# A change to a kernel

A Trainium2 kernel in Tile for eight cores. Each change is traced through the code before it is run; then its result is given, and at the end why.

## The inputs

From the reference program:

~~~python
D_MODEL = 1024
BATCH = 1
SEQ = 256
DEPTH = 1
PLE_DIM = 256
HEAD_DIM = 64
NSA_HEADS = 8
NSA_KV_GROUPS = 2
NSA_GROUP_SIZE = NSA_HEADS // NSA_KV_GROUPS
NSA_CMP_LEN = 32
NSA_CMP_STRIDE = 16
NSA_SLC_BLOCK = 64
NSA_SLC_TOPK = 16
NSA_LOCAL_BLOCKS = 2
NSA_WINDOW = 512
DSA_HEADS = 8
IDX_HEADS = 8
IDX_DIM = 32
DSA_TOPK_MAX = 256
Q_BLOCK = 128
REL_BUCKETS = 32
REL_MAX_EXACT = 16
REL_MAX_DIST = 128
N_EXPERTS = 32
TOP_K = 4
D_FF = 1024
SWIGLU_LIMIT = 7.0
SWIGLU_ALPHA = 1.702
MOE_ROWS = 256
EPS = 1e-6
NEG_INF = -1e30
NSA_W = NSA_HEADS * HEAD_DIM
DSA_W = DSA_HEADS * HEAD_DIM
IN_SPLITS = (NSA_W, 6 * NSA_KV_GROUPS * HEAD_DIM, 3 * NSA_HEADS, DSA_W, DSA_W, DSA_W,
             IDX_HEADS * IDX_DIM, IDX_DIM, IDX_HEADS, D_MODEL, D_MODEL)
D_IN = sum(IN_SPLITS)
kernel_name = "hybrid_nsa_dsa_moe_block"
~~~

The reference program's inputs, by name, type and shape, before any split over the cores:

~~~text
x: bfloat16 [1, 256, 1024]
p: bfloat16 [1, 1, 256, 256]
w_in: bfloat16 [1, 1024, 5184]
g_mix: bfloat16 [1, 1024]
g_q_nsa: bfloat16 [1, 64]
g_k_nsa: bfloat16 [1, 64]
g_q_dsa: bfloat16 [1, 64]
g_k_dsa: bfloat16 [1, 64]
pe_ck: bfloat16 [1, 32, 64]
w_ck1: bfloat16 [1, 32, 64, 64]
w_ck2: bfloat16 [1, 64, 64]
pe_cv: bfloat16 [1, 32, 64]
w_cv1: bfloat16 [1, 32, 64, 64]
w_cv2: bfloat16 [1, 64, 64]
w_branch_a: bfloat16 [1, 512, 1024]
w_branch_b: bfloat16 [1, 512, 1024]
w_out: bfloat16 [1, 1024, 1024]
rel_bias: bfloat16 [32, 16]
g_ffn: bfloat16 [1, 1024]
w_router: bfloat16 [1, 1024, 32]
b_router: bfloat16 [1, 32]
w_e1: bfloat16 [1, 32, 1024, 2048]
b_e1: bfloat16 [1, 32, 2048]
w_e2: bfloat16 [1, 32, 1024, 1024]
b_e2: bfloat16 [1, 32, 1024]
g_ple: bfloat16 [1, 1024]
w_ple: bfloat16 [1, 256, 1024]
w_ple_gate: bfloat16 [1, 1024, 1024]
~~~

## The kernel

This version passes the check below. Parts that the changes do not touch are left out, as marked.

~~~python
import math
import numpy as np
import ml_dtypes
from concourse import mybir
import concourse.bass as bass
BF = mybir.dt.bfloat16
F32 = mybir.dt.float32
HF = mybir.dt.float16
I32 = mybir.dt.int32
ALU = mybir.AluOpType
ACTF = mybir.ActivationFunctionType
AX = mybir.AxisListType
A8 = ("core_a", "core_b", "hbm")
GROUPS = [list(range(8))]
NEG = -1e30
CAP = 64
EPS = 1e-6
# ... lines 18 to 29 left out
def dump(tc, name, ap):
    pass
def _constants():
# ... lines 33 to 37 left out
    oh = np.zeros((33, 512), np.float32)
    oh[bucket, np.arange(512)] = (n >= 0)
    oh[32] = np.where(n < 0, NEG, 0.0)
    iota = np.broadcast_to(np.arange(1, CAP + 1, dtype=np.float32), (128, CAP))
    return iota.astype(ml_dtypes.bfloat16), oh.astype(ml_dtypes.bfloat16)
def kernel(tc, ins, outs):
    nc = tc.nc
    V, S, G, T = nc.vector, nc.scalar, nc.gpsimd, nc.tensor
    out = outs[0]
    pid = nc.partition_id()
    grp = pid // 4
    iota_np, oh_np = _constants()
    iota_d = nc.inline_tensor(iota_np, name="k_iota")
    oh_d = nc.inline_tensor(oh_np, name="k_oh")
# ... lines 52 to 66 stand in the diff
        nc.scalar.dma_start(out=x_sb[:, 1, :], in_=xin[:, 1, :])
        vrow = kp.tile([32, 128], BF, name="vrow")
        V.memset(vrow[:], 0.0)
        nc.scalar.dma_start(out=vrow[0:8, :], in_=ins["g_mix"][0].rearrange("(k p) -> k p", p=128))
        gmx = kp.tile([128, 8], F32, name="gmx")
        vecT = kp.tile([128, 32], F32, name="vecT")
        ones = kp.tile([128, 128], BF, name="ones")
        zero = kp.tile([128, 480], BF, name="zero")
        ident = kp.tile([128, 128], BF, name="ident")
        flip = kp.tile([128, 128], BF, name="flip")
        upper = kp.tile([128, 128], BF, name="upper")
        identh = kp.tile([128, 128], HF, name="identh")
        onesf = kp.tile([128, 128], F32, name="onesf")
        iota = kp.tile([128, CAP], BF, name="iota")
        V.memset(ones[:], 1.0)
        V.memset(zero[:], 0.0)
        V.memset(onesf[:], 1.0)
        def select(dst, src, n, sign, cm, base, op, fill):
            G.affine_select(out=dst, in_=src, pattern=[[sign, n]], compare_op=op, fill=fill, base=base,
                            channel_multiplier=cm)
        select(ident[:], ones[:], 128, -1, 1, 0, ALU.is_equal, 0.0)
        bd = kp.tile([128, 4], F32, name="bd")
        sel32 = kp.tile([128, 32], BF, name="sel32")
        rep32 = kp.tile([32, 4, 32], F32, name="rep32")
        band = kp.tile([32, 224], BF, name="band")
# ... lines 92 to 102 left out
        sc = kp.tile([128, 8], F32, name="sc")
# ... lines 104 to 108 left out
        gq = vecT[:, 24:25]
        gk = vecT[:, 25:26]
# ... lines 111 to 113 left out
        def load_chunk(pool, c):
            if c == 12:
                t = pool.tile([128, 8, 1024], BF, name="wch")
                src = ins["w_ple_gate"][0].rearrange("(k p) c -> p k c", p=128)
            elif c % 3 == 2:
                t = pool.tile([128, 8, 1024], BF, name="wch")
                src = ins["w_e2"][0, c // 3].rearrange("(k p) d -> p k d", p=128)
            else:
                h = c % 3
                t = pool.tile([128, 4, 2048], BF, name="wch")
                src = ins["w_e1"][0, c // 3].rearrange("(k p) f -> p k f", p=128)[:, 4 * h:4 * h + 4]
            part = t.shape[1] // 4
            for q in range(4):
                d = nc.sync.dma_start(out=t[:, q * part:(q + 1) * part], in_=src[:, q * part:(q + 1) * part])
                if len(stream) >= 3:
                    tc.add_manual_dep(d.ins, stream[-3].ins.name,
# ... lines 130 to 135 left out
        p1 = ph1b.__enter__()
        p1b = p1
        ph1a = tc.tile_pool(name="ph1a", bufs=1, side="right")
        p1 = ph1a.__enter__()
        with tc.tile_pool(name="ps1", bufs=1, space=bass.MemoryType.PSUM) as pp:
            def ps_tr(shape, name, dt=HF):
                return pp.tile(shape, dt, name=name, tag="tr", bufs=2)
            def ps_mm(shape, name):
                return pp.tile(shape, F32, name=name, tag="mm", bufs=4)
            def ps_acc(shape, name):
                return pp.tile(shape, F32, name=name, tag="acc", bufs=2)
            def allgather(dst, src):
                with tc.collective(replica_groups=GROUPS, shared_outs=[dst], sems=1) as cc:
                    (recv,) = cc.sems
                    inc = cc.remote_dma_broadcast_einops(dst, src, remote_sem=recv, repeat="R p f -> S p R f")
                    cc.wait_inc(recv, inc, acquire=[dst])
            win = ins["w_in"][0].rearrange("(k p) c -> p k c", p=128)
            wIk = p1.tile([128, 8, 40], BF, name="wIk")
            wIq = p1.tile([128, 8, 256], BF, name="wIq")
            wA = p1.tile([128, 8, 512], BF, name="wA")
            wC = p1.tile([128, 8, 2, 64], BF, name="wC")
            wG = p1.tile([128, 8, 2, 128], BF, name="wG")
            wg3 = p1.tile([128, 8, 3], BF, name="wg3")
            nc.sync.dma_start(out=wIk[:], in_=win[:, :, 3096:3136])
            nc.sync.dma_start(out=wIq[:], in_=win[:, :, 2840:3096])
            oh = p1.tile([33, 512], BF, name="oh")
            rb = p1.tile([33, 2], BF, name="rb")
            V.memset(rb[:], 1.0)
            nc.gpsimd.dma_start(out=rb[0:32, 0:1], in_=ins["rel_bias"][:, bass.ds(pid, 1)])
            nc.gpsimd.dma_start(out=rb[0:32, 1:2], in_=ins["rel_bias"][:, bass.ds(pid + 8, 1)])
            nc.gpsimd.dma_start(out=oh[:], in_=oh_d[:, :])
            nc.gpsimd.dma_start(out=vrow[8:16, :], in_=ins["g_ffn"][0].rearrange("(k p) -> k p", p=128))
            nc.gpsimd.dma_start(out=vrow[16:24, :], in_=ins["g_ple"][0].rearrange("(k p) -> k p", p=128))
            nc.gpsimd.dma_start(out=vrow[24:25, 0:64], in_=ins["g_q_nsa"][0:1, :])
            nc.gpsimd.dma_start(out=vrow[24:25, 64:128], in_=ins["g_q_dsa"][0:1, :])
# ... lines 171 to 199 stand in the diff
            nc.sync.dma_start(out=wO[:], in_=ins["w_out"][0].rearrange("(k p) c -> p k c", p=128))
            wR = p1b.tile([128, 32], BF, name="wR")
            bR = p1b.tile([128, 32], BF, name="bR")
            pt = kp.tile([32, 256], BF, name="pt")
            for c in range(4):
                load_chunk(wmp, c)
            def warm(n, lhs, rhs):
                w = ps_acc([128, 512], "warm")
                for _ in range(n):
                    T.matmul(w[:, :rhs.shape[-1]], lhs, rhs, start=True, stop=True)
            hT = p1.tile([128, 8, 256], HF, name="hT")
            xT = p1.tile([128, 8, 256], BF, name="xT")
            sqj = p1.tile([128, 1024], BF, name="sqj")
            ssx = p1.tile([128, 2], F32, name="ssx")
            msx = p1.tile([128, 2], F32, name="msx")
            rsx = p1.tile([128, 2], F32, name="rsx")
            hrs = p1.tile([128, 2], F32, name="hrs")
            wk = p1.tile([128, 8, 32], F32, name="wk")
            wkh = p1.tile([128, 8, 4, 32], HF, name="wkh")
            wkl = p1.tile([128, 8, 4, 32], HF, name="wkl")
            ho = p1.tile([128, 8, 32], F32, name="ho")
            hoh = p1.tile([128, 8, 32], HF, name="hoh")
            hol = p1.tile([128, 8, 32], HF, name="hol")
            ikh = p1.tile([128, 256], HF, name="ikh")
            ikl = p1.tile([128, 256], HF, name="ikl")
            iq = p1.tile([128, 2, 4, 32], F32, name="iq")
            iqh = p1.tile([128, 2, 4, 32], HF, name="iqh")
            iql = p1.tile([128, 2, 4, 32], HF, name="iql")
            iw = p1.tile([32, 8], F32, name="iw")
            iwm = p1.tile([128, 2, 4], F32, name="iwm")
            iws = p1.tile([128, 2], F32, name="iws")
            selw32 = p1.tile([128, 2, 32], F32, name="selw32")
            rl = p1.tile([128, 2, 256], F32, name="rl")
            rdg = p1.tile([128, 2, 128], F32, name="rdg")
            rbc = p1.tile([128, 256], F32, name="rbc")
# ... lines 235 to 240 stand in the diff
                warm(8, ones[:], zero[:])
                gps = ps_tr([128, 8], "gps", BF)
                T.transpose(gps[:], vrow[0:8, :], ident[0:8, 0:8])
                V.tensor_copy(gmx[:], gps[:])
                V.tensor_copy(rep32[:], ident[0:32, 0:32].unsqueeze(1).to_broadcast([32, 4, 32]))
                for z in range(4):
                    r = slice(32 * z, 32 * z + 32)
                    V.tensor_copy(sel32[r, :], ident[r, r])
                xq = [pp.tile([128, 4, 256], BF, name=f"xq{q}", tag="mm", bufs=4) for q in range(2)]
# ... lines 250 to 255 stand in the diff
                S.copy(wkh[:], wk4)
                V.tensor_tensor(ho[:], xT[:, :, bass.ds(pid * 32, 32)], gb8, ALU.mult)
                V.tensor_copy(hoh[:], ho[:])
                V.tensor_tensor(hol[:], ho[:], hoh[:], ALU.subtract)
                V.tensor_tensor(wkl[:], wk4, wkh[:], ALU.subtract)
                for i in range(2):
                    S.activation(sqj[:], x_sb[:, i, :], ACTF.Square, accum_out=ssx[:, i:i + 1])
                iqps = ps_mm([128, 2, 32], "iqps")
                for b in range(2):
                    for n, hh in enumerate((hoh, hol)):
                        for k in range(8):
                            T.matmul(iqps[:, b, :], wIq[:, k, b * 128:(b + 1) * 128], hh[:, k, :],
                                     start=(n == 0 and k == 0), stop=(n == 1 and k == 7))
                ikps = ps_mm([128, 256], "ikps")
                for k in range(8):
                    T.matmul(ikps[:], wkh[:, k].rearrange("p a b -> p (a b)"), xT[:, k, :], start=(k == 0), stop=False)
                V.tensor_tensor(iq[:], iqps[:].unsqueeze(2).to_broadcast([128, 2, 4, 32]),
                                bd[:].unsqueeze(1).unsqueeze(3).to_broadcast([128, 2, 4, 32]), ALU.mult)
                V.tensor_copy(iqh[:], iq[:])
# ... lines 275 to 293 stand in the diff
                for i in range(2):
                    T.matmul(rbc_ps[:, i * 128:(i + 1) * 128], onesf[:], rdg[:, i, :], start=True, stop=True)
                sps0 = ps_mm([128, 256], "sidx0")
                sps1 = ps_mm([128, 256], "sidx1")
                for b, sp in ((0, sps0), (1, sps1)):
                    for n, (l, r) in enumerate(((iqh, ikh), (iql, ikh), (iqh, ikl))):
                        T.matmul(sp[:], l[:, b].rearrange("p a b -> p (a b)"), r[:], start=(n == 0), stop=(n == 2))
                V.tensor_tensor(iwm[:], iwr[:], bd[:].unsqueeze(1).to_broadcast([128, 2, 4]), ALU.mult)
# ... lines 302 to 499 stand in the diff
            nc.gpsimd.dma_start(out=bR[:], in_=ins["b_router"][0:1, :].partition_broadcast(128))
            nc.gpsimd.dma_start(out=vecb[0:64, :], in_=ins["b_e1"][0].rearrange("e (k p) -> (e k) p", p=128))
            nc.gpsimd.dma_start(out=vecb[64:96, :], in_=ins["b_e2"][0].rearrange("e (k p) -> (e k) p", p=128))
            nc.gpsimd.dma_start(out=iota[:], in_=iota_d[:, :])
            nc.gpsimd.dma_start(out=pt[:], in_=ins["p"][0, 0])
            ph1a.__exit__(None, None, None)
            p1 = p1b
            wlp = late.__enter__()
            for c in range(4, 8):
                load_chunk(wlp, c)
            allgather(all_o[:], mine_o[:])
            bps_ = ps_tr([128, 96], "bps", BF)
            T.transpose(bps_[:], vecb[:], ident[0:96, 0:96])
            V.tensor_copy(bT[:], bps_[:])
            warm(24, identh[:], mine_o[:])
            bps = []
            for j, wt in enumerate((wBa, wBb)):
                ps = ps_mm([128, 256], f"br{j}")
                bps.append(ps)
                for r in range(8):
                    T.matmul(ps[:], wt[:, r, :], all_o[:, r, :], start=(r == 0), stop=(r == 7))
            mrg = p1.tile([128, 2, 256], F32, name="mrg")
            for j in range(2):
                V.scalar_tensor_tensor(mrg[:, j, :], tg[:, j, :], 1.0, bps[j][:], ALU.add, ALU.mult)
            mine_m = kp.tile([128, 256], HF, name="mine_m")
# ... lines 525 to 592 left out
            for i in range(2):
# ... lines 594 to 600 left out
                V.scalar_tensor_tensor(em[:, i, :], ex[:, i, :], 1.0, msk[:, i, :], ALU.mult, ALU.mult,
                                       accum_out=es[:, i:i + 1])
# ... lines 603 to 622 left out
        with tc.tile_pool(name="ph2", bufs=2) as p2:
# ... lines 624 to 626 left out
            with tc.tile_pool(name="ps2", bufs=1, space=bass.MemoryType.PSUM) as pq:
                yT = [pq.tile([128, 2, 256], F32, name=f"yT{b}") for b in range(4)]
                def gather(e):
                    ps = pq.tile([128, 8, CAP], F32, name=f"xg{e}", tag="ab"[e % 2])
# ... lines 631 to 636 left out
                for e in range(4):
# ... lines 638 to 645 left out
                    for k in range(8):
                        for h in range(2):
                            for f in range(8):
                                c0 = h * 1024 + f * 128
# ... lines 650 to 664 left out
                    def bias(c0):
# ... lines 666 to 692 left out
                for b in range(4):
                    dst = yb[:, b // 2, :, 2 * (b % 2):2 * (b % 2) + 2, :].rearrange("p s d t -> p d s t")
                    src = yT[b][:].rearrange("p d (s t) -> p d s t", s=8)
# ... lines 696 to 700 left out
            for hf in range(2):
                ybv = yb[:, hf].rearrange("p s d t -> p s (d t)")
                yov = yown[:, hf].rearrange("p d t -> p (d t)")
                with tc.collective(replica_groups=GROUPS, shared_outs=[yov], shared_ins=[ybv], sems=1) as cc:
                    (recv,) = cc.sems
                    inc = cc.remote_dma_broadcast_einops(yov, ybv, remote_sem=recv, reduce="R p S f -> S p f", op=ALU.add)
                    cc.wait_inc(recv, inc, acquire=[yov], acquire_for_writing=[ybv])
            with tc.tile_pool(name="ps3", bufs=1, space=bass.MemoryType.PSUM) as pr3:
# ... lines 709 to 742 left out
                oT = p2.tile([128, 8, 32], BF, name="oTf", bufs=1)
# ... lines 744 to 757 left out
~~~

## The check

Each version is built for the chip and then run in the instruction-level simulator with its race detector on. The run must end, and the outputs must be finite and agree with the reference within bounds. A version can fail by a data race, a semaphore race, a deadlock, NaN or inf, wrong values, a read of memory that it has not written, or a refusal by the build. The simulator fills memory that was never written with NaN and refuses most reads of bytes that still belong to an earlier tile. Tile gives a tile its slot at its first write; tiles of one tag take their slots in the order in which the code first writes them, while other ready work may be reordered; a deadlock over slots is found when the kernel is built.

## Change 1, to the kernel above

~~~diff
--- before.py
+++ after.py
@@ -52,15 +52,28 @@
     u_d = nc.dram_tensor("k_u", [2, 512], BF)
     with tc.tile_pool(name="keep", bufs=1) as kp, \
          tc.tile_pool(name="wmain", bufs=4) as wmp:
-        def rsqrt(dst, src, pool, shape, tag):
+        def rsqrt_steps(dst, src, pool, shape, tag):
             y = pool.tile(shape, F32, name=f"rsq_y_{tag}", bufs=1)
             a = pool.tile(shape, F32, name=f"rsq_a_{tag}", bufs=1)
-            V.tensor_scalar(a[:].bitcast(I32), src.bitcast(I32), 1, None, ALU.arith_shift_right)
-            V.tensor_scalar(y[:].bitcast(I32), a[:].bitcast(I32), -1.0, float(0x5F3759DF), ALU.mult, ALU.add)
-            for it in range(2):
-                V.tensor_tensor(a[:], y[:], y[:], ALU.mult)
-                V.scalar_tensor_tensor(a[:], a[:], -0.5, src, ALU.mult, ALU.mult)
-                V.scalar_tensor_tensor(dst if it == 1 else y[:], a[:], 1.5, y[:], ALU.add, ALU.mult)
+            steps = [
+                lambda: V.tensor_scalar(a[:].bitcast(I32), src.bitcast(I32), 1, None, ALU.arith_shift_right),
+                lambda: V.tensor_scalar(y[:].bitcast(I32), a[:].bitcast(I32), -1.0, float(0x5F3759DF), ALU.mult, ALU.add),
+            ]
+            for o in (y[:], dst):
+                steps += [
+                    lambda: V.tensor_tensor(a[:], y[:], y[:], ALU.mult),
+                    lambda: V.scalar_tensor_tensor(a[:], a[:], -0.5, src, ALU.mult, ALU.mult),
+                    lambda o=o: V.scalar_tensor_tensor(o, a[:], 1.5, y[:], ALU.add, ALU.mult),
+                ]
+            return steps
+        def rsqrt(*args):
+            for st in rsqrt_steps(*args):
+                st()
+        def interleave(*seqs):
+            for n in range(max(len(q) for q in seqs)):
+                for q in seqs:
+                    if n < len(q):
+                        q[n]()
         x_sb = kp.tile([128, 2, 1024], BF, name="x_sb")
         xin = ins["x"][0].rearrange("(i p) d -> p i d", p=128)
         nc.sync.dma_start(out=x_sb[:, 0, :], in_=xin[:, 0, :])
@@ -171,29 +184,28 @@
             nc.gpsimd.dma_start(out=vrow[25:26, 0:64], in_=ins["g_k_nsa"][0:1, :])
             nc.gpsimd.dma_start(out=vrow[25:26, 64:128], in_=ins["g_k_dsa"][0:1, :])
             nc.gpsimd.dma_start(out=vrow[26:27, :], in_=ins["g_ffn"][0:1, bass.ds(pid * 128, 128)])
-            col = 0
-            for base, dyn in ((0, pid), (1304, pid), (512 + 256, grp), (1816, pid), (512 + 512, grp),
-                              (512 + 384, grp), (512 + 640, grp), (2328, pid)):
-                nc.sync.dma_start(out=wA[:, :, col:col + 64], in_=win[:, :, bass.ds(base + dyn * 64, 64)])
-                col += 64
-            for j in range(2):
-                nc.sync.dma_start(out=wC[:, :, j, :], in_=win[:, :, bass.ds(512 + 128 * j + grp * 64, 64)])
             wck = p1.tile([128, 2, 16, 64], BF, name="wck")
             wc2 = p1.tile([64, 2, 64], BF, name="wc2")
             pe = p1.tile([16, 2, 2, 64], BF, name="pe")
+            def load_a(cols):
+                for col, base, dyn in cols:
+                    nc.sync.dma_start(out=wA[:, :, col:col + 64], in_=win[:, :, bass.ds(base + dyn * 64, 64)])
+            for j in range(2):
+                nc.sync.dma_start(out=wC[:, :, j, :], in_=win[:, :, bass.ds(512 + 128 * j + grp * 64, 64)])
+            load_a(((0, 0, pid), (64, 1304, pid), (128, 512 + 256, grp), (192, 1816, pid), (256, 512 + 512, grp)))
             for j, nm in ((0, "ck"), (1, "cv")):
                 for h in range(2):
                     nc.sync.dma_start(out=wck[64 * h:64 * h + 64, j],
                                       in_=ins["w_%s1" % nm][0, 16 * h:16 * h + 16].rearrange("l d e -> d l e"))
+                nc.gpsimd.dma_start(out=pe[:, j], in_=ins["pe_%s" % nm][0].rearrange("(h l) d -> l h d", h=2))
+            load_a(((320, 512 + 384, grp), (384, 512 + 640, grp), (448, 2328, pid)))
+            for j, nm in ((0, "ck"), (1, "cv")):
                 nc.gpsimd.dma_start(out=wc2[:, j, :], in_=ins["w_%s2" % nm][0])
-                nc.gpsimd.dma_start(out=pe[:, j], in_=ins["pe_%s" % nm][0].rearrange("(h l) d -> l h d", h=2))
             nc.gpsimd.dma_start(out=wg3[:], in_=win[:, :, bass.ds(1280 + pid * 3, 3)])
             for j in range(2):
                 nc.sync.dma_start(out=wG[:, :, j, :], in_=win[:, :, bass.ds(3136 + 1024 * j + pid * 128, 128)])
             wBa = p1b.tile([128, 8, 128], BF, name="wBa")
             wBb = p1b.tile([128, 8, 128], BF, name="wBb")
-            G.memset(wBa[64:128], 0.0)
-            G.memset(wBb[0:64], 0.0)
             nc.sync.dma_start(out=wBa[0:64], in_=ins["w_branch_a"][0].rearrange("(r d) c -> d r c", d=64))
             nc.sync.dma_start(out=wBb[64:128], in_=ins["w_branch_b"][0].rearrange("(r d) c -> d r c", d=64))
             wO = p1b.tile([128, 8, 128], BF, name="wO")
@@ -235,6 +247,51 @@
             acc = p1.tile([32, 256], F32, name="acc")
             gb8 = gmx[:].unsqueeze(2).to_broadcast([128, 8, 32])
             wk4 = wk[:].unsqueeze(2).to_broadcast([128, 8, 4, 32])
+            m8 = p1.tile([32, 8], F32, name="m8")
+            mine_p = kp.tile([32, 256], BF, name="mine_p")
+            pens = p1b.tile([32, 8, 256], BF, name="pens")
+            u_sb = p1.tile([2, 512], BF, name="u_sb")
+            toep = p1.tile([128, 2, 384], BF, name="toep")
+            wCd = p1.tile([128, 8, 2, 2, 64], BF, name="wCd")
+            Z = p1.tile([128, 2, 16, 16], HF, name="Z")
+            vS = p1.tile([128, 2, 128], HF, name="vS")
+            vW = p1.tile([128, 2, 128], HF, name="vW")
+            vD = p1.tile([128, 2, 128], HF, name="vD")
+            vC = p1.tile([128, 128], HF, name="vC")
+            kS = p1.tile([128, 256], HF, name="kS")
+            kW = p1.tile([128, 256], HF, name="kW")
+            kD = p1.tile([128, 256], HF, name="kD")
+            kC = p1.tile([128, 16], HF, name="kC")
+            Pc = p1.tile([128, 2, 128], HF, name="Pc")
+            P = p1.tile([128, 2, 3, 256], HF, name="P")
+            sq = p1.tile([128, 2, 5, 64], F32, name="sq")
+            ssq = p1.tile([128, 2, 5], F32, name="ssq")
+            rq = p1.tile([128, 2, 5], F32, name="rq")
+            qn = p1.tile([128, 2, 5, 64], HF, name="qn")
+            gt3 = p1.tile([128, 2, 3], F32, name="gt3")
+            qT = p1.tile([128, 256], HF, name="qT")
+            hd = p1.tile([64, 2, 15], HF, name="hd")
+            pc = p1.tile([64, 2], F32, name="pc")
+            hu = p1.tile([64, 2, 15], F32, name="hu")
+            ht = p1.tile([64, 2, 15], F32, name="ht")
+            kcf = p1.tile([15, 64], F32, name="kcf")
+            kcq = p1.tile([15, 64], F32, name="kcq")
+            kcs = p1.tile([15, 1], F32, name="kcs")
+            kcr = p1.tile([15, 1], F32, name="kcr")
+            kcn = p1.tile([15, 64], HF, name="kcn")
+            tg = p1b.tile([128, 2, 256], HF, name="tg")
+            tgf = p1.tile([128, 2, 256], F32, name="tgf")
+            sums = p1.tile([128, 2, 4], F32, name="sums")
+            gts = p1.tile([128, 2, 4], F32, name="gts")
+            mx = p1.tile([128, 2, 4], F32, name="mx")
+            rs = p1.tile([128, 2, 4], F32, name="rs")
+            mine_o = kp.tile([128, 256], HF, name="mine_o")
+            V.memset(gts[:], 1.0)
+            G.tensor_copy(wCd[:], wC[:].unsqueeze(3).to_broadcast([128, 8, 2, 2, 64]))
+            for t in (kS, kW, kD, kC, Pc, vS, vW, vD, vC):
+                G.memset(t[:], 0.0)
+            G.memset(wBa[64:128], 0.0)
+            G.memset(wBb[0:64], 0.0)
             EN = mybir.EngineType
             with tc.manual_schedule(engines={EN.PE, EN.DVE, EN.Activation}):
                 S.activation(iws[0:1, 0:1], ones[0:1, 0:1], ACTF.Exp)
@@ -250,6 +307,9 @@
                 for i in range(2):
                     for k in range(8):
                         T.transpose(xq[k // 4][:, k % 4, i * 128:(i + 1) * 128], x_sb[:, i, k * 128:(k + 1) * 128], ident[:])
+                warm(9, ones[:], zero[:])
+                V.tensor_copy(identh[:], ident[:])
+                V.tensor_copy(band[:, 96:128], ident[0:32, 0:32])
                 V.tensor_tensor(wk[:], wIk[:, :, 0:32], gb8, ALU.mult)
                 S.copy(xT[:, 0:4, :], xq[0][:])
                 V.tensor_copy(xT[:, 4:8, :], xq[1][:])
@@ -275,19 +335,30 @@
                 V.tensor_tensor(iql[:], iq[:], iqh[:], ALU.subtract)
                 for k in range(8):
                     T.matmul(ikps[:], wkl[:, k].rearrange("p a b -> p (a b)"), xT[:, k, :], start=False, stop=(k == 7))
-                iwps = ps_mm([32, 8], "iwps")
+                iwps = ps_tr([32, 8], "iwps", F32)
                 for n, hh in enumerate((hoh, hol)):
                     for k in range(8):
                         T.matmul(iwps[:], hh[:, k, :], wIk[:, k, 32:40], start=(n == 0 and k == 0), stop=(n == 1 and k == 7))
+                u_ps = ps_tr([2, 512], "u_ps", F32)
+                T.matmul(u_ps[:], rb[:], oh[:], start=True, stop=True)
                 V.tensor_scalar(msx[:], ssx[:], 1.0 / 1024, EPS, ALU.mult, ALU.add)
-                rsqrt(rsx[:], msx[:], p1, [128, 2], "x")
+                def ht_step(k):
+                    return lambda: V.tensor_scalar(hT[:, k, :], xT[:, k, :], gmx[:, k:k + 1], None, ALU.mult)
+                interleave(rsqrt_steps(rsx[:], msx[:], p1, [128, 2], "x"), [ht_step(k) for k in range(4)])
+                for k in range(4, 8):
+                    S.activation(hT[:, k, :], xT[:, k, :], ACTF.Copy, scale=gmx[:, k:k + 1])
+                for i in range(2):
+                    V.tensor_scalar(rdg[:, i, :], ident[:], rsx[:, i:i + 1], None, ALU.mult)
                 V.tensor_scalar(hrs[:], rsx[:], 0.5, None, ALU.mult)
-                for i in range(2):
-                    V.tensor_scalar(rdg[:, i, :], ident[:], rsx[:, i:i + 1], None, ALU.mult)
                 S.copy(ikh[:], ikps[:])
                 V.tensor_tensor(ikl[:], ikps[:], ikh[:], ALU.subtract)
                 S.copy(iw[:], iwps[:])
-                iwr = ps_mm([128, 2, 4], "iwr")
+                S.copy(u_sb[:], u_ps[:])
+                nc.gpsimd.dma_start(out=u_d[:, :], in_=u_sb[:])
+                for h in range(2):
+                    ud = u_d[:, :]
+                    nc.gpsimd.dma_start(out=toep[:, h, :], in_=bass.AP(ud.tensor, h * 512, [[1, 128], [1, 384]]))
+                iwr = ps_tr([128, 2, 4], "iwr", F32)
                 T.matmul(iwr[:].rearrange("p a b -> p (a b)"), rep32[:].rearrange("p a b -> p (a b)"), iw[:],
                          start=True, stop=True)
                 rbc_ps = ps_mm([128, 256], "rbc_ps")
@@ -302,198 +373,215 @@
                 V.tensor_reduce(iws[:], iwm[:], AX.X, ALU.add)
                 for b in range(2):
                     V.tensor_scalar(selw32[:, b, :], sel32[:], iws[:, b:b + 1], None, ALU.mult)
-                S.copy(rbc[:], rbc_ps[:])
                 S.activation(rl[:, 0, :], sps0[:], ACTF.Relu)
                 V.tensor_scalar(rl[:, 1, :], sps1[:], 0.0, None, ALU.max)
+                S.copy(rbc[:], rbc_ps[:])
                 accp = ps_mm([32, 256], "accp")
                 for b in range(2):
                     T.matmul(accp[:], selw32[:, b, :], rl[:, b, :], start=(b == 0), stop=(b == 1))
-                for k in range(4):
-                    V.tensor_scalar(hT[:, k, :], xT[:, k, :], gmx[:, k:k + 1], None, ALU.mult)
                 V.tensor_tensor(acc[:], accp[:], rbc[0:32, :], ALU.mult)
                 V.tensor_tensor(acc[:], acc[:], cau[:, bass.ds(224 - pid * 32, 256)], ALU.add)
-                for k in range(4, 8):
-                    S.activation(hT[:, k, :], xT[:, k, :], ACTF.Copy, scale=gmx[:, k:k + 1])
-                V.tensor_copy(identh[:], ident[:])
-                V.tensor_copy(band[:, 96:128], ident[0:32, 0:32])
-            m8 = p1.tile([32, 8], F32, name="m8")
-            for it in range(8):
-                V.max(m8[:], acc[:])
-                V.match_replace(acc[:], m8[:], acc[:], -3e38)
-            mine_p = kp.tile([32, 256], BF, name="mine_p")
-            V.tensor_scalar(mine_p[:], acc[:], -2e38, NEG, ALU.is_gt, ALU.mult)
-            pens = p1b.tile([32, 8, 256], BF, name="pens")
-            allgather(pens[:], mine_p[:])
-            vps = ps_tr([128, 32], "vps", BF)
-            T.transpose(vps[:], vrow[:], ident[0:32, 0:32])
-            V.tensor_copy(vecT[:], vps[:])
-            u_ps = ps_mm([2, 512], "u_ps")
-            T.matmul(u_ps[:], rb[:], oh[:], start=True, stop=True)
-            u_sb = p1.tile([2, 512], BF, name="u_sb")
-            V.tensor_copy(u_sb[:], u_ps[:])
-            nc.scalar.dma_start(out=u_d[:, :], in_=u_sb[:])
-            toep = p1.tile([128, 2, 384], BF, name="toep")
-            for h in range(2):
-                ud = u_d[:, :]
-                nc.scalar.dma_start(out=toep[:, h, :],
-                                    in_=bass.AP(ud.tensor, h * 512, [[1, 128], [1, 384]]))
-            vS = p1.tile([128, 2, 128], HF, name="vS")
-            vW = p1.tile([128, 2, 128], HF, name="vW")
-            vD = p1.tile([128, 2, 128], HF, name="vD")
-            vC = p1.tile([128, 128], HF, name="vC")
-            for t in (vS, vW, vD, vC):
-                G.memset(t[:], 0.0)
-            kS = p1.tile([128, 256], HF, name="kS")
-            kW = p1.tile([128, 256], HF, name="kW")
-            kD = p1.tile([128, 256], HF, name="kD")
-            kC = p1.tile([128, 16], HF, name="kC")
-            for t in (kS, kW, kD, kC):
-                G.memset(t[:], 0.0)
-            sq = p1.tile([128, 2, 5, 64], F32, name="sq")
-            ssq = p1.tile([128, 2, 5], F32, name="ssq")
-            rq = p1.tile([128, 2, 5], F32, name="rq")
-            qn = p1.tile([128, 2, 5, 64], HF, name="qn")
-            gt3 = p1.tile([128, 2, 3], F32, name="gt3")
-            V.tensor_scalar(sc[:, 0:1], gq, 0.125, None, ALU.mult)
-            V.tensor_scalar(sc[:, 2:4], msx[:], EPS, None, ALU.mult)
-            aps = []
-            for i in range(2):
-                qs = slice(i * 128, (i + 1) * 128)
-                ps = ps_mm([128, 512], f"a_ps{i}")
-                aps.append(ps)
-                for k in range(8):
-                    T.matmul(ps[:], hT[:, k, qs], wA[:, k, :], start=(k == 0), stop=(k == 7))
-                S.activation(sq[:, i].rearrange("p a b -> p (a b)"), ps[:, 0:320], ACTF.Square)
-                S.activation(vS[:, i, 0:64], ps[:, 320:384], ACTF.Copy, scale=rsx[:, i:i + 1])
-                S.activation(vW[:, i, 0:64], ps[:, 384:448], ACTF.Copy, scale=rsx[:, i:i + 1])
-                S.activation(vD[:, i, 64:128], ps[:, 448:512], ACTF.Copy, scale=rsx[:, i:i + 1])
-                V.tensor_reduce(ssq[:, i], sq[:, i], AX.X, ALU.add)
-                V.tensor_scalar(ssq[:, i], ssq[:, i], 1.0 / 64, sc[:, 2 + i:3 + i], ALU.mult, ALU.add)
-            rsqrt(rq[:], ssq[:], p1, [128, 2, 5], "q")
-            qps = ps_tr([128, 3, 256], "qps")
-            for i in range(2):
-                V.tensor_tensor(qn[:, i], aps[i][:, 0:320].rearrange("p (a b) -> p a b", a=5),
-                                rq[:, i].unsqueeze(2).to_broadcast([128, 5, 64]), ALU.mult)
-            for i in range(2):
-                cs = slice(i * 128, (i + 1) * 128)
-                flat = qn[:, i].rearrange("p a b -> p (a b)")
-                T.transpose(qps[:, 0, cs], flat[:, 0:128], identh[:])
-                T.transpose(qps[:, 1, cs], flat[:, 128:256], identh[:])
-                T.transpose(qps[0:64, 2, cs], flat[:, 256:320], identh[:])
-            qT = p1.tile([128, 256], HF, name="qT")
-            V.tensor_scalar(qT[:], qps[:, 0, :], sc[:, 0:1], None, ALU.mult)
-            S.activation(kS[0:64, :], qps[0:64, 1, :], ACTF.Copy, scale=gk[0:64])
-            S.activation(kD[64:128, :], qps[64:128, 1, :], ACTF.Copy, scale=gk[64:128])
-            S.activation(kW[0:64, :], qps[0:64, 2, :], ACTF.Copy, scale=gk[0:64])
-            for i in range(2):
-                ps = ps_mm([128, 4], f"gt_ps{i}")
-                for k in range(8):
-                    T.matmul(ps[:, 0:3], hT[:, k, i * 128:(i + 1) * 128], wg3[:, k, :], start=(k == 0), stop=(k == 7))
-                S.activation(gt3[:, i, :], ps[:, 0:3], ACTF.Tanh, scale=hrs[:, i:i + 1])
-            pps = ps_tr([128, 2, 16], "pps", BF)
-            Z = p1.tile([128, 2, 16, 16], HF, name="Z")
-            wCd = p1.tile([128, 8, 2, 2, 64], BF, name="wCd")
-            G.tensor_copy(wCd[:], wC[:].unsqueeze(3).to_broadcast([128, 8, 2, 2, 64]))
-            for j in range(2):
-                T.transpose(pps[:, j, :], pe[:, j].rearrange("l h d -> l (h d)"), ident[0:16, 0:16])
-                V.tensor_copy(Z[:, j, :, 15], pps[:, j, :])
-            rv = rbc[:].rearrange("p (c l) -> p l c", l=16)
-            for j in range(2):
-                ps = ps_mm([128, 256], f"c_ps{j}")
-                for k in range(8):
-                    T.matmul(ps[:], wCd[:, k, j].rearrange("p a b -> p (a b)"), hT[:, k, :],
-                             start=(k == 0), stop=(k == 7))
-                zv = ps[:].rearrange("p (c l) -> p l c", l=16)
-                V.tensor_tensor(Z[0:64, j, :, 0:15], zv[0:64, :, 0:15], rv[0:64, :, 0:15], ALU.mult)
-                V.tensor_tensor(Z[64:128, j, :, 0:15], zv[64:128, :, 1:16], rv[64:128, :, 1:16], ALU.mult)
-            hd = p1.tile([64, 2, 16], HF, name="hd")
-            for j in range(2):
-                ps = ps_mm([64, 16], f"h_ps{j}")
-                for l in range(16):
-                    T.matmul(ps[:], wck[:, j, l, :], Z[:, j, l, :], start=(l == 0), stop=(l == 15))
-                pc = p1.tile([64, 1], F32, name=f"pc{j}")
-                hu = p1.tile([64, 15], F32, name=f"hu{j}")
-                ht = p1.tile([64, 15], F32, name=f"ht{j}")
-                V.tensor_copy(pc[:], ps[:, 15:16])
-                V.tensor_scalar(hu[:], ps[:, 0:15], pc[:], None, ALU.add)
-                S.activation(ht[:], hu[:], ACTF.Tanh, scale=0.5)
-                V.scalar_tensor_tensor(hd[:, j, 0:15], ht[:], 1.0, hu[:], ALU.add, ALU.mult)
-            kc_ps = ps_mm([15, 2, 64], "kc_ps")
-            for j in range(2):
-                T.matmul(kc_ps[:, j, :], hd[:, j, 0:15], wc2[:, j, :], start=True, stop=True)
-            kcf = p1.tile([15, 64], F32, name="kcf")
-            kcq = p1.tile([15, 64], F32, name="kcq")
-            kcs = p1.tile([15, 1], F32, name="kcs")
-            kcr = p1.tile([15, 1], F32, name="kcr")
-            kcn = p1.tile([15, 64], HF, name="kcn")
-            V.tensor_scalar(kcf[:], kc_ps[:, 0, :], 0.5, None, ALU.mult)
-            S.mul(vC[0:15, 0:64], kc_ps[:, 1, :], 0.5)
-            V.scalar_tensor_tensor(kcq[:], kcf[:], 1.0, kcf[:], ALU.mult, ALU.mult, accum_out=kcs[:])
-            V.tensor_scalar(kcs[:], kcs[:], 1.0 / 64, EPS, ALU.mult, ALU.add)
-            rsqrt(kcr[:], kcs[:], p1, [15, 1], "kc")
-            V.tensor_scalar(kcn[:], kcf[:], kcr[:], None, ALU.mult)
-            kcps = ps_tr([64, 16], "kcps")
-            T.transpose(kcps[:, 0:15], kcn[:], identh[0:15, 0:15])
-            V.tensor_scalar(kC[0:64, 0:15], kcps[:, 0:15], gk[0:64], None, ALU.mult)
-            dump(tc, "kC", kC)
-            dump(tc, "vC", vC)
-            tg = p1b.tile([128, 2, 256], HF, name="tg")
-            tgf = p1.tile([128, 2, 256], F32, name="tgf")
-            for j in range(2):
-                ps = ps_mm([128, 256], f"g_ps{j}")
-                for k in range(8):
-                    T.matmul(ps[:], wG[:, k, j, :], hT[:, k, :], start=(k == 0), stop=(k == 7))
-                V.tensor_tensor(tgf[:, j, :], ps[:], rbc[:], ALU.mult)
-                S.activation(tg[:, j, :], tgf[:, j, :], ACTF.Tanh, scale=0.5)
-            sums = p1.tile([128, 2, 4], F32, name="sums")
-            gts = p1.tile([128, 2, 4], F32, name="gts")
-            V.memset(gts[:], 1.0)
-            V.tensor_scalar(gts[:, :, 0:3], gt3[:], 0.5, 0.5, ALU.mult, ALU.add)
-            V.memset(gts[0:31, 0, 0:1], 0.0)
-            mx = p1.tile([128, 2, 4], F32, name="mx")
-            rs = p1.tile([128, 2, 4], F32, name="rs")
-            Pc = p1.tile([128, 2, 128], HF, name="Pc")
-            G.memset(Pc[:], 0.0)
-            P = p1.tile([128, 2, 3, 256], HF, name="P")
-            mine_o = kp.tile([128, 256], HF, name="mine_o")
-            for i in range(2):
-                nk = 128 * (i + 1)
-                off = 128 * (1 - i)
-                qs = slice(i * 128, (i + 1) * 128)
-                for b, (kt, hh) in enumerate(((kC, 0), (kS, 0), (kW, 0), (kD, 1))):
-                    sp = ps_mm([128, 256], f"s{i}{b}")
-                    n = 15 if b == 0 else nk
-                    if b == 0:
-                        st = 159 - 128 * i
-                        bias = toep[:, 0, st:st + 16 * 14 + 1:16]
+                def max_step():
+                    V.max(m8[:], acc[:])
+                def rep_step():
+                    V.match_replace(acc[:], m8[:], acc[:], -3e38)
+                topk = [max_step, rep_step] * 8
+                pps = ps_tr([128, 2, 16], "pps", BF)
+                for j in range(2):
+                    T.transpose(pps[:, j, :], pe[:, j].rearrange("l h d -> l (h d)"), ident[0:16, 0:16])
+                rv = rbc[:].rearrange("p (c l) -> p l c", l=16)
+                cps = []
+                for j in range(2):
+                    ps = ps_mm([128, 256], f"c_ps{j}")
+                    cps.append(ps)
+                    for k in range(8):
+                        T.matmul(ps[:], wCd[:, k, j].rearrange("p a b -> p (a b)"), hT[:, k, :], start=(k == 0), stop=(k == 7))
+                aps = []
+                for i in range(2):
+                    ps = ps_mm([128, 320], f"a_ps{i}")
+                    aps.append(ps)
+                    for k in range(8):
+                        T.matmul(ps[:], hT[:, k, i * 128:(i + 1) * 128], wA[:, k, 0:320], start=(k == 0), stop=(k == 7))
+                    S.activation(sq[:, i].rearrange("p a b -> p (a b)"), ps[:], ACTF.Square)
+                for j in range(2):
+                    zv = cps[j][:].rearrange("p (c l) -> p l c", l=16)
+                    interleave(topk[4 * j:4 * j + 4],
+                               [lambda: V.tensor_tensor(Z[0:64, j, :, 0:15], zv[0:64, :, 0:15], rv[0:64, :, 0:15], ALU.mult),
+                                lambda: V.tensor_tensor(Z[64:128, j, :, 0:15], zv[64:128, :, 1:16], rv[64:128, :, 1:16], ALU.mult),
+                                lambda: V.tensor_copy(Z[:, j, :, 15], pps[:, j, :])])
+                vps = ps_tr([128, 32], "vps", BF)
+                T.transpose(vps[:], vrow[:], ident[0:32, 0:32])
+                V.tensor_copy(vecT[:], vps[:])
+                V.tensor_scalar(sc[:, 0:1], gq, 0.125, None, ALU.mult)
+                V.tensor_scalar(sc[:, 2:4], msx[:], EPS, None, ALU.mult)
+                hps = []
+                for j in range(2):
+                    ps = ps_tr([64, 16], f"h_ps{j}", F32)
+                    hps.append(ps)
+                    for l in range(16):
+                        T.matmul(ps[:], wck[:, j, l, :], Z[:, j, l, :], start=(l == 0), stop=(l == 15))
+                V.tensor_reduce(ssq[:, 0], sq[:, 0], AX.X, ALU.add)
+                V.tensor_scalar(ssq[:, 0], ssq[:, 0], 1.0 / 64, sc[:, 2:3], ALU.mult, ALU.add)
+                topk[8]()
+                V.tensor_reduce(ssq[:, 1], sq[:, 1], AX.X, ALU.add)
+                V.tensor_scalar(ssq[:, 1], ssq[:, 1], 1.0 / 64, sc[:, 3:4], ALU.mult, ALU.add)
+                vps_ = []
+                for i in range(2):
+                    ps = ps_mm([128, 192], f"v_ps{i}")
+                    vps_.append(ps)
+                    for k in range(8):
+                        T.matmul(ps[:], hT[:, k, i * 128:(i + 1) * 128], wA[:, k, 320:512], start=(k == 0), stop=(k == 7))
+                cmp1 = []
+                for j in range(2):
+                    cmp1 += [lambda j=j: V.tensor_copy(pc[:, j:j + 1], hps[j][:, 15:16]),
+                             lambda j=j: V.tensor_scalar(hu[:, j], hps[j][:, 0:15], pc[:, j:j + 1], None, ALU.add)]
+                cmp1 += [lambda j=j: V.scalar_tensor_tensor(hd[:, j], ht[:, j], 1.0, hu[:, j], ALU.add, ALU.mult)
+                         for j in range(2)]
+                rqs = rsqrt_steps(rq[:], ssq[:], p1, [128, 2, 5], "q")
+                tk = topk[9:]
+                interleave(rqs[0:6], tk[0:6], cmp1[0:4])
+                for j in range(2):
+                    S.activation(ht[:, j], hu[:, j], ACTF.Tanh, scale=0.5)
+                interleave(rqs[6:8], tk[6:7], cmp1[4:6])
+                V.tensor_scalar(mine_p[:], acc[:], -2e38, NEG, ALU.is_gt, ALU.mult)
+                allgather(pens[:], mine_p[:])
+                kc_ps = ps_tr([15, 2, 64], "kc_ps", F32)
+                for j in range(2):
+                    T.matmul(kc_ps[:, j, :], hd[:, j], wc2[:, j, :], start=True, stop=True)
+                for i in range(2):
+                    V.tensor_tensor(qn[:, i], aps[i][:].rearrange("p (a b) -> p a b", a=5),
+                                    rq[:, i].unsqueeze(2).to_broadcast([128, 5, 64]), ALU.mult)
+                V.tensor_scalar(kcf[:], kc_ps[:, 0, :], 0.5, None, ALU.mult)
+                S.mul(vC[0:15, 0:64], kc_ps[:, 1, :], 0.5)
+                qps = ps_tr([128, 3, 256], "qps")
+                for i in range(2):
+                    cs = slice(i * 128, (i + 1) * 128)
+                    flat = qn[:, i].rearrange("p a b -> p (a b)")
+                    T.transpose(qps[:, 0, cs], flat[:, 0:128], identh[:])
+                    T.transpose(qps[:, 1, cs], flat[:, 128:256], identh[:])
+                    T.transpose(qps[0:64, 2, cs], flat[:, 256:320], identh[:])
+                V.scalar_tensor_tensor(kcq[:], kcf[:], 1.0, kcf[:], ALU.mult, ALU.mult, accum_out=kcs[:])
+                V.tensor_scalar(kcs[:], kcs[:], 1.0 / 64, EPS, ALU.mult, ALU.add)
+                rks = rsqrt_steps(kcr[:], kcs[:], p1, [15, 1], "kc")
+                rks[0]()
+                rks[1]()
+                V.tensor_scalar(qT[:], qps[:, 0, :], sc[:, 0:1], None, ALU.mult)
+                S.activation(kS[0:64, :], qps[0:64, 1, :], ACTF.Copy, scale=gk[0:64])
+                S.activation(kW[0:64, :], qps[0:64, 2, :], ACTF.Copy, scale=gk[0:64])
+                S.activation(kD[64:128, :], qps[64:128, 1, :], ACTF.Copy, scale=gk[64:128])
+                gtp = ps_mm([128, 2, 4], "gtp")
+                for i in range(2):
+                    for k in range(8):
+                        T.matmul(gtp[:, i, 0:3], hT[:, k, i * 128:(i + 1) * 128], wg3[:, k, :], start=(k == 0), stop=(k == 7))
+                for i in range(2):
+                    S.activation(gt3[:, i, :], gtp[:, i, 0:3], ACTF.Tanh, scale=hrs[:, i:i + 1])
+                for i in range(2):
+                    for n, (vt, c0) in enumerate(((vS, 0), (vW, 0), (vD, 64))):
+                        if n < 2:
+                            S.activation(vt[:, i, c0:c0 + 64], vps_[i][:, 64 * n:64 * n + 64], ACTF.Copy, scale=rsx[:, i:i + 1])
+                def scores(ps, i, kt, hh, n, bias, pen=False):
+                    T.matmul(ps, flip[:], bias, start=True, stop=False)
+                    if pen:
+                        for r in range(4):
+                            T.matmul(ps, band[:, 96 - 32 * r:224 - 32 * r], pens[:, 4 * i + r, :n], start=False, stop=False)
+                    T.matmul(ps, qT[:, i * 128:(i + 1) * 128], kt[:, :n], start=False, stop=True)
+                def soft(ps, i, b, dst):
+                    S.activation(dst, ps, ACTF.Exp, bias=mx[:, i, b:b + 1], accum_out=sums[:, i, b:b + 1])
+                def norm(i, b, dst):
+                    V.tensor_scalar(dst, dst, rs[:, i, b:b + 1], gts[:, i, b:b + 1], ALU.mult, ALU.mult)
+                nks = (128, 256)
+                spw = []
+                for i in range(2):
+                    nk, off = nks[i], 128 * (1 - i)
+                    sp = ps_mm([128, 2, nk], f"sw{i}")
+                    spw.append(sp)
+                    for b, kt in ((0, kS), (1, kW)):
+                        scores(sp[:, b, :], i, kt, 0, nk, toep[:, 0, off:off + nk])
+                for i in range(2):
+                    for st in rks[2 + 2 * i:4 + 2 * i]:
+                        st()
+                    V.tensor_reduce(mx[:, i, 0:2], spw[i][:], AX.X, ALU.max, negate=True)
+                    for b in range(2):
+                        soft(spw[i][:, b, :], i, b, P[:, i, b, :nks[i]])
+                for st in rks[6:8]:
+                    st()
+                V.tensor_scalar(kcn[:], kcf[:], kcr[:], None, ALU.mult)
+                kcps = ps_tr([64, 16], "kcps")
+                T.transpose(kcps[:, 0:15], kcn[:], identh[0:15, 0:15])
+                V.tensor_scalar(gts[:, :, 0:2], gt3[:, :, 1:3], 0.5, 0.5, ALU.mult, ALU.add)
+                V.tensor_scalar(gts[:, :, 2:3], gt3[:, :, 0:1], 0.5, 0.5, ALU.mult, ALU.add)
+                V.memset(gts[0:31, 0, 2:3], 0.0)
+                V.tensor_scalar(kC[0:64, 0:15], kcps[:, 0:15], gk[0:64], None, ALU.mult)
+                V.reciprocal(rs[:, 0, 0:2], sums[:, 0, 0:2])
+                for b in range(2):
+                    norm(0, b, P[:, 0, b, :128])
+                spc = ps_mm([128, 2, 16], "spc")
+                for i in range(2):
+                    st = 159 - 128 * i
+                    scores(spc[:, i, 0:15], i, kC, 0, 15, toep[:, 0, st:st + 16 * 14 + 1:16])
+                V.tensor_reduce(mx[:, :, 2:3].rearrange("p a b -> p (a b)"), spc[:, :, 0:15], AX.X, ALU.max, negate=True)
+                for i in range(2):
+                    soft(spc[:, i, 0:15], i, 2, Pc[:, i, 0:15])
+                V.reciprocal(rs[:, 1, 0:2], sums[:, 1, 0:2])
+                for b in range(2):
+                    norm(1, b, P[:, 1, b, :])
+                V.reciprocal(rs[:, :, 2], sums[:, :, 2])
+                for i in range(2):
+                    norm(i, 2, Pc[:, i, 0:15])
+                spd = []
+                for i in range(2):
+                    nk, off = nks[i], 128 * (1 - i)
+                    sp = ps_mm([128, nk], f"sd{i}")
+                    spd.append(sp)
+                    scores(sp[:], i, kD, 1, nk, toep[:, 1, off:off + nk], pen=True)
+                for i in range(2):
+                    S.activation(vD[:, i, 64:128], vps_[i][:, 128:192], ACTF.Copy, scale=rsx[:, i:i + 1])
+                tps, PTs, oTs = [], [], []
+                for i in range(2):
+                    tp = ps_tr([128, 5 + 2 * i, 128], f"tp{i}")
+                    tps.append(tp)
+                    nb = i + 1
+                    for b in range(2):
+                        for kb in range(nb):
+                            T.transpose(tp[:, b * nb + kb, :], P[:, i, b, kb * 128:(kb + 1) * 128], identh[:])
+                    T.transpose(tp[:, 2 * nb, :], Pc[:, i, :], identh[:])
+                for i in range(2):
+                    n0 = 2 * (i + 1) + 1
+                    PT = p1.tile([128, 7, 128], HF, name=f"PT{i}")
+                    PTs.append(PT)
+                    S.copy(PT[:, :n0, :], tps[i][:, :n0, :])
+                    V.reduce_max(mx[:, i, 3:4], spd[i][:], AX.X, negate=True)
+                    soft(spd[i][:], i, 3, P[:, i, 2, :nks[i]])
+                for i in range(2):
+                    V.reciprocal(rs[:, i, 3:4], sums[:, i, 3:4])
+                    norm(i, 3, P[:, i, 2, :nks[i]])
+                for i in range(2):
+                    nb, n0 = i + 1, 2 * (i + 1) + 1
+                    oT = ps_acc([128, 128], f"oT{i}")
+                    oTs.append(oT)
+                    for b, vt in ((0, vS), (1, vW)):
+                        for kb in range(nb):
+                            T.matmul(oT[:], vt[:, kb, :], PTs[i][:, b * nb + kb, :], start=(b == 0 and kb == 0), stop=False)
+                    T.matmul(oT[:], vC[:], PTs[i][:, 2 * nb, :], start=False, stop=False)
+                for i in range(2):
+                    nb, n0 = i + 1, 2 * (i + 1) + 1
+                    for kb in range(nb):
+                        T.transpose(tps[i][:, n0 + kb, :], P[:, i, 2, kb * 128:(kb + 1) * 128], identh[:])
+                    V.tensor_copy(PTs[i][:, n0:n0 + nb, :], tps[i][:, n0:n0 + nb, :])
+                for i in range(2):
+                    nb, n0 = i + 1, 2 * (i + 1) + 1
+                    for kb in range(nb):
+                        T.matmul(oTs[i][:], vD[:, kb, :], PTs[i][:, n0 + kb, :], start=False, stop=(kb == nb - 1))
+                    if i == 0:
+                        S.copy(mine_o[:, 0:128], oTs[i][:])
                     else:
-                        bias = toep[:, hh, off:off + nk]
-                    T.matmul(sp[:, :n], flip[:], bias, start=True, stop=False)
-                    if b == 3:
-                        for r in range(4):
-                            T.matmul(sp[:, :n], band[:, 96 - 32 * r:224 - 32 * r], pens[:, 4 * i + r, :nk],
-                                     start=False, stop=False)
-                    T.matmul(sp[:, :n], qT[:, qs], kt[:, :n], start=False, stop=True)
-                    V.reduce_max(mx[:, i, b:b + 1], sp[:, :n], AX.X, negate=True)
-                    dst = Pc[:, i, 0:15] if b == 0 else P[:, i, b - 1, :nk]
-                    S.activation(dst, sp[:, :n], ACTF.Exp, bias=mx[:, i, b:b + 1], accum_out=sums[:, i, b:b + 1])
-                    V.reciprocal(rs[:, i, b:b + 1], sums[:, i, b:b + 1])
-                    V.tensor_scalar(dst, dst, rs[:, i, b:b + 1], gts[:, i, b:b + 1], ALU.mult, ALU.mult)
-                blocks = [("c", Pc[:, i, :], vC[:])]
-                for b, vt in ((0, vS), (1, vW), (2, vD)):
-                    for kb in range(i + 1):
-                        blocks.append((b, P[:, i, b, kb * 128:(kb + 1) * 128], vt[:, kb, :]))
-                tp = ps_tr([128, 7, 128], f"tp{i}")
-                PT = p1.tile([128, 7, 128], HF, name=f"PT{i}")
-                for n, (_, blk, _) in enumerate(blocks):
-                    T.transpose(tp[:, n, :], blk, identh[:])
-                nb = len(blocks)
-                S.copy(PT[:, :nb // 2, :], tp[:, :nb // 2, :])
-                V.tensor_copy(PT[:, nb // 2:nb, :], tp[:, nb // 2:nb, :])
-                oT = ps_acc([128, 128], f"oT{i}")
-                for n, (_, _, vt) in enumerate(blocks):
-                    T.matmul(oT[:], vt, PT[:, n, :], start=(n == 0), stop=(n == nb - 1))
-                V.tensor_copy(mine_o[:, qs], oT[:])
+                        V.tensor_copy(mine_o[:, 128:256], oTs[i][:])
+                for j in range(2):
+                    ps = ps_mm([128, 256], f"g_ps{j}")
+                    for k in range(8):
+                        T.matmul(ps[:], wG[:, k, j, :], hT[:, k, :], start=(k == 0), stop=(k == 7))
+                    V.tensor_tensor(tgf[:, j, :], ps[:], rbc[:], ALU.mult)
+                    S.activation(tg[:, j, :], tgf[:, j, :], ACTF.Tanh, scale=0.5)
             dump(tc, "mine_o", mine_o)
             all_o = p1b.tile([128, 8, 256], HF, name="all_o")
             nc.gpsimd.dma_start(out=wR[:], in_=ins["w_router"][0])
~~~

### Trace

1. Hunks in order.
 - `rsqrt` becomes `rsqrt_steps`, a list of 8 closures on `a` and `y`, with an `interleave` helper.
 - Loads: the `wA` columns are split into two `load_a` calls; `wC`, `wck` and `pe` are reordered; the memsets of `wBa[64:128]` and `wBb[0:64]` move later.
 - Allocations move ahead of the manual section. `hd` becomes [64,2,15], and `pc`, `hu` and `ht` become shared tiles. The `wCd` copy and the memsets of k, v and Pc move to GpSimd work ahead of the section.
 - `identh` and `band[:,96:128]` are written earlier, after a `warm(9)`.
 - `iwps`, `u_ps` and `iwr` use tag `tr`; the `u_d` and `toep` DMAs move to the gpsimd queue.
 - The whole of attention enters `manual_schedule` for PE, DVE and Activation. Branch order becomes slc, win, cmp, dsa. Tags are `mm` (4), `tr` (2) and `acc` (2).

2. `rsqrt_steps`. Steps 0 and 1 make the seed. The loop `for o in (y[:], dst)` adds three each time, and `lambda o=o` binds the output, so step 4 writes `y` and step 7 writes `dst`. `a`, `y` and `src` do not change within one call. That is the old arithmetic. Uses: "x" runs all 8 against four `ht_step`s; "q" runs 0:6 then 6:8; "kc" runs 0, 1, then 2:4, 4:6, 6:8. Every list is emptied once.

3. Top-k count: `[max_step, rep_step] * 8` is 16 steps. j=0 takes 0..3, j=1 takes 4..7, `topk[8]()` takes one, and `tk` is 9..15: `tk[0:6]` takes 9..14 and `tk[6:7]` takes 15. `mine_p` is computed after step 15. Does a late lambda see the wrong `j` or `zv`? The Z lambdas run inside `interleave` in the same trip; `cmp1` uses `j=j`.

4. Loads. Columns 0, 64, 128, 192, 256 are bases 0, 1304, 768, 1816, 1024; then 320, 384, 448 are 896, 1152, 2328. The old list gave the same columns. The memsets and DMAs of `wBa` and `wBb` touch opposite partition halves, so their order does not matter.

5. `tr`, two slots, in order up to bps: gps, iwps, u_ps, iwr, pps, vps, h_ps0, h_ps1, kc_ps, qps, kcps, tp0, tp1, bps.
 - `iwr` needs a slot: `S.copy(iw...)` frees iwps.
 - `pps` takes u_ps's slot after `S.copy(u_sb...)`; `vps` takes iwr's after `iwm`.
 - h_ps0 and h_ps1 need pps and vps freed. DVE reads pps in the Z interleave and vps in `vecT`, both before anything on DVE that needs h_ps.
 - kc_ps and qps follow `hu` of both j. kcps takes kc_ps's slot after `kcf` and `S.mul(vC...)`. tp0 and tp1 take qps and kcps, read by `qT`, kS, kW, kD and `kC`.
 No cycle appears in this tag.

6. `mm`, four slots. After xq0, xq1, iqps, ikps come rbc_ps, sidx0, sidx1, accp, then c_ps0, c_ps1, a_ps0, a_ps1, each freed by rbc, the two relus and `acc`. v_ps0 and v_ps1 take the c_ps slots after Z. gtp and sw0 take the a_ps slots after `qn`. Could sw1 wait for v_ps0, whose `vD` read comes after the sd scores? Allocation is from the free pool, and gtp is free after the two gt3 Tanh, which precede every `soft` on ACT; sw1 takes gtp's slot. spc and sd0 take sw0's and sw1's slots after the Exps; sd1 takes spc's after `soft(spc...)`. v_ps0 and v_ps1 stay live throughout. The `vD` copies then free them for g_ps0 and g_ps1. The ring closes without a cycle.

7. Engine order. DVE's `hd` waits on ACT `ht`; ACT has sq0, sq1, ht0, ht1 ahead of the kS copies, and ht needs only `hu`, already issued on DVE. PE's kc_ps waits on `hd`. `kcps` on PE sits after sw0 and sw1 and waits on `kcn`; DVE reaches `kcn` after reducing spw, already written by PE. spd waits for `pens`, whose source `mine_p` precedes it on DVE. The engine that runs the collective's wait is not printed.

8. PSUM shapes and bits. sw1 is 2*256*4 = 2048 bytes, one bank. Does the second branch's `start=True` spoil the first? The Trainium skill says first_mm clears bits, not data, and branch b=0 is already complete. gtp, spc and kc_ps work likewise. oT0 and oT1 hold open groups across transposes, but each has its own `acc` bank and the transposes write tp banks, so their bits survive. tp0 is 5*128*2 = 1280 bytes, tp1 1792.

9. Block indices. i=0: nb=1, slots 0, 1, then cmp 2, dsa 3 of 5. i=1: nb=2, slots 0..3, cmp 4, dsa 5, 6 of 7. `S.copy(PT[:, :n0...])` reads 3 or 5 written blocks; dsa is copied from n0. PE's second writing of `tps` follows ACT's read of the bank; Tile serializes same-bank accesses of two engines.

10. Gates. Branch order is slc 0, win 1, cmp 2, dsa 3. `gts[:, :, 0:2]` takes gt3 1:3, `gts[:, :, 2:3]` takes gt3 0:1, column 3 keeps 1.0, and rows 0:31 of i=0 are zeroed at column 2. This matches the old gating.

11. Reads before writes. `gq` is read after `V.tensor_copy(vecT[:], vps[:])`; `rq` and `sc[:,2:4]` precede their uses. Z columns 0..14 come from both halves and column 15 from pps. Pc, kC, vC and the unused halves of k and v are zeroed by GpSimd. hd's 15 columns are all written. `identh` now precedes every use, and so does `band`.

12. The `u_d` round trip. Two DMAs on one queue have no completion order, the Trainium skill says, so the toep load needs a wait on the store. The store names `u_d[:, :]` and the load is built on `ud.tensor`, the same tensor; Tile tracks RAW by access history. The last index is 127+383 = 510 of 512.

13. Operands. `mx[:, :, 2:3].rearrange("p a b -> p (a b)")` merges a size-1 dim, giving [128,2] with step 4, the shape of reducing [128,2,15]. Z inputs start in matching quadrants (0 or 64), with one PSUM input each. GpSimd touches only SBUF. Space: the same tiles move and a few merge, so growth is nil.

14. Weighing. No fault is established. The riskiest new access is sw1 while both v_ps tiles are held, closed by `S.activation(gt3[:, i, :], gtp[:, i, 0:3]...)` freeing gtp. The smaller residues are the collective inside the manual section and the merged `mx` view. The forecast is a pass.

Verdict before the run: it passes the check (chance of passing: 79 in 100).

### Result

The version passed the check.

## Why change 1 passed

A near version read memory that it had not written, or went out of bounds:

~~~text
concourse.bass_interp.WorkerFailure: Worker process crashed during simulation: 1 (exit code 1), 2 (exit code 1), 3 (exit code 1), 4 (exit code 1), 5 (exit code 1), 6 (exit code 1), 7 (exit code 1), 8 (exit code 1)
Worker 1 raised RuntimeError: Attempt to read data for sbuf tensor pens_260 (id: 78) accessed memory that's uninitialized
(The other workers' errors are in this exception's `raised`, and on stderr.)
~~~

From that version to this one:

~~~diff
--- before.py
+++ after.py
@@ -445,4 +445,5 @@
                 interleave(rqs[6:8], tk[6:7], cmp1[4:6])
                 V.tensor_scalar(mine_p[:], acc[:], -2e38, NEG, ALU.is_gt, ALU.mult)
+                allgather(pens[:], mine_p[:])
                 kc_ps = ps_tr([15, 2, 64], "kc_ps", F32)
                 for j in range(2):
@@ -508,5 +509,6 @@
                 kcps = ps_tr([64, 16], "kcps")
                 T.transpose(kcps[:, 0:15], kcn[:], identh[0:15, 0:15])
-                V.tensor_scalar(gts[:, :, 0:3], gt3[:], 0.5, 0.5, ALU.mult, ALU.add)
+                V.tensor_scalar(gts[:, :, 0:2], gt3[:, :, 1:3], 0.5, 0.5, ALU.mult, ALU.add)
+                V.tensor_scalar(gts[:, :, 2:3], gt3[:, :, 0:1], 0.5, 0.5, ALU.mult, ALU.add)
                 V.memset(gts[0:31, 0, 2:3], 0.0)
                 V.tensor_scalar(kC[0:64, 0:15], kcps[:, 0:15], gk[0:64], None, ALU.mult)
@@ -581,5 +583,4 @@
                     V.tensor_tensor(tgf[:, j, :], ps[:], rbc[:], ALU.mult)
                     S.activation(tg[:, j, :], tgf[:, j, :], ACTF.Tanh, scale=0.5)
-            allgather(pens[:], mine_p[:])
             dump(tc, "mine_o", mine_o)
             all_o = p1b.tile([128, 8, 256], HF, name="all_o")
~~~

The riskiest spot is the gathered penalty tile `pens`. The code fills it in one place only, `allgather(pens[:], mine_p[:])`, and the dsa scores read it: `band[:, 96 - 32 * r:224 - 32 * r], pens[:, 4 * i + r, :n]`. In the passing version the gather stands right after `V.tensor_scalar(mine_p[:], ...)`, before those matmuls in program order.

The rule comes from the code and the settled semantics. `cc.wait_inc(recv, inc, acquire=[dst])` holds no engine; it makes this core's later accesses of `dst` wait for the count. A matmul written earlier gets no such wait.

In the near version the gather came after `S.activation(tg[:, j, :], ...)`, behind the scores. The message names it: `pens_260` "accessed memory that's uninitialized". The reading instruction is not named; likely it is the first `band`/`pens` matmul, the only printed reader.

The near version also differs in the gates: it wrote `gts[:, :, 0:3]` from `gt3[:]` unshifted, though the new branch order puts cmp third. Its run stopped before that could show; likely wrong values, not run. The passing version shifts the columns.

On a chip. No chip run of this version is shown, and a pass in the simulator leaves that open.

The trace in hindsight. The forecast was right. Step 7 comes nearest to the decisive place: it puts `mine_p` ahead of the scores that need `pens`, and step 10 settles the gate order. The 16 top-k steps, 2048 bytes for sw1, 1280 and 1792 for the tp tiles and last index 510 recount correctly.

Step 7 leaves open which engine runs the collective's wait; none needs to, since the declaration binds later accesses of `pens`. Step 14 ranks the `mm` slots first, though the near failure lay in the gather's place. The pass settles, for the build and simulator, the `mm` slots, the collective inside the manual section and the merged `mx` view.

To carry over. When attention code moves past a collective, check that the gather whose `wait_inc` acquires a buffer still stands in program order before every read of that buffer, and that gate columns follow any reordering of branches.
